# A change to a kernel

A Trainium2 kernel in Tile. Each change is traced through the code before it is run; then its result is given, and at the end why.

## The inputs

From the reference program:

~~~python
D_MODEL = 1024
BATCH = 1
SEQ = 1024
DEPTH = 1
GRID_W = 64
CTX_LEN = 256
EPS = 1e-6
GLA_HEADS = 4
GLA_DK = 64
GLA_DV = 128
GLA_QK = GLA_HEADS * GLA_DK
GLA_V = GLA_HEADS * GLA_DV
GLA_RANK = 16
GLA_TAU = 16.0
GLA_CHUNK = 64
FNET_GROUPS = 4
FNET_GD = 64
FNET_W = FNET_GROUPS * FNET_GD
RG_HEADS = 4
RG_HD = 64
RG_W = RG_HEADS * RG_HD
RG_C = 8.0
CONV_W = 4
CONV_LEFT = 1
MIX_W = GLA_V + FNET_W + RG_W
D_FF = -(-8 * D_MODEL // (3 * 256)) * 256
OFF_K = GLA_QK
OFF_V = OFF_K + GLA_QK
OFF_DEC = OFF_V + GLA_V
OFF_OG = OFF_DEC + 2 * GLA_RANK
OFF_F = OFF_OG + GLA_V
OFF_RX = OFF_F + FNET_W
OFF_RG = OFF_RX + RG_W
N_IN = OFF_RG + RG_W
IN_SPLITS = (OFF_K, OFF_V, OFF_DEC, OFF_OG, OFF_F, OFF_RX, OFF_RG)
kernel_name = 'hybrid_gla_fnet_rglru_prefix_dit'
_drawn_inputs = setup_inputs
def setup_inputs(seed: int = 0) -> dict:
    key = jax.random.key(seed)
    ks = jax.random.split(key, 26)
    D = D_MODEL
    def nrm(k, shape, s):
        return jax.random.normal(k, shape, jnp.float32) * s
    u = jax.random.uniform(ks[19], (DEPTH, 2, RG_W), jnp.float32, 0.9, 0.999)
    p = u ** (1.0 / RG_C)
    rg_lam = jnp.log(p) - jnp.log1p(-p)
    return {
        'x': nrm(ks[0], (BATCH, SEQ, D), 1.0),
        'c': nrm(ks[1], (BATCH, D), 1.0),
        'ctx': nrm(ks[2], (BATCH, CTX_LEN, D), 1.0),
        'c_ctx': nrm(ks[3], (D,), 1.0),
        'w_ada': nrm(ks[4], (DEPTH, D, 6 * D), D ** -0.5),
        'b_ada': nrm(ks[5], (DEPTH, 6 * D), 0.01),
        'g_pre_mix': 1.0 + nrm(ks[6], (DEPTH, D), 0.05),
        'g_post_mix': 1.0 + nrm(ks[7], (DEPTH, D), 0.05),
        'g_pre_ffn': 1.0 + nrm(ks[8], (DEPTH, D), 0.05),
        'g_post_ffn': 1.0 + nrm(ks[9], (DEPTH, D), 0.05),
        'w_in': nrm(ks[10], (DEPTH, D, N_IN), D ** -0.5),
        'w_dec': nrm(ks[11], (DEPTH, 2, GLA_RANK, GLA_QK), GLA_RANK ** -0.5),
        'b_dec': nrm(ks[12], (DEPTH, 2, GLA_QK), 0.1),
        'g_gla': 1.0 + nrm(ks[13], (DEPTH, GLA_DV), 0.05),
        'w_conv': nrm(ks[14], (DEPTH, CONV_W, RG_W), CONV_W ** -0.5),
        'b_conv': nrm(ks[15], (DEPTH, RG_W), 0.01),
        'w_rg_a': nrm(ks[16], (DEPTH, 2, RG_HEADS, RG_HD, RG_HD), RG_HD ** -0.5),
        'b_rg_a': nrm(ks[17], (DEPTH, 2, RG_W), 0.01),
        'w_rg_x': nrm(ks[18], (DEPTH, 2, RG_HEADS, RG_HD, RG_HD), RG_HD ** -0.5),
        'b_rg_x': nrm(ks[20], (DEPTH, 2, RG_W), 0.01),
        'rg_lam': rg_lam,
        'w_out': nrm(ks[21], (DEPTH, MIX_W, D), MIX_W ** -0.5),
        'w_ffn_gate': nrm(ks[22], (DEPTH, D, D_FF), D ** -0.5),
        'w_ffn_up': nrm(ks[23], (DEPTH, D, D_FF), D ** -0.5),
        'w_ffn_down': nrm(ks[24], (DEPTH, D_FF, D), D_FF ** -0.5),
    }
def setup_inputs(seed=0):
    import zlib
    import numpy as np
    out = dict(_drawn_inputs(seed))
    spreads = {}
    factors = {'ctx': 2.971,
     'b_ada': 2.997,
     'b_dec': 6.745,
     'g_gla': 8.0,
     'b_conv': 5.612,
     'b_rg_a': 64.0,
     'b_rg_x': 64.0}
    for name, (base, spread) in spreads.items():
        noise = np.random.default_rng([zlib.crc32(name.encode()), seed]).standard_normal(out[name].shape)
        drawn = base * np.exp(spread * noise) if base else spread * noise
        out[name] = jnp.asarray(drawn.astype(out[name].dtype))
    for name, factor in factors.items():
        out[name] = (out[name] * factor).astype(out[name].dtype)
    return out
~~~

## The kernel

This version passes the check below. Parts that the changes do not touch are left out, as marked.

~~~python
import math
from contextlib import ExitStack
import numpy as np
import concourse.bass as bass
import concourse.tile as tile
from concourse import mybir
from concourse._compat import with_exitstack
F32 = mybir.dt.float32
F32R = mybir.dt.float32r
I32 = mybir.dt.int32
AF = mybir.ActivationFunctionType
ALU = mybir.AluOpType
P = 128
D = 1024
T = 1024
TC = 256
KB = D // P
EPS = 1e-6
DFF = 2816
NFF = DFF // P
TB = T // P
C_Q, C_K, C_V, C_DEC, C_OG, C_F, C_RX, C_RG = 0, 256, 512, 1024, 1056, 1568, 1824, 2080
S_C, S_CC, S_GPM, S_BSH, S_BSC, S_BDEC, S_WCONV, S_BCONV = 0, 8, 16, 24, 32, 40, 44, 52
S_BRA, S_BRX, S_LAM, S_GGLA, S_N = 54, 58, 62, 66, 67
NPG = 43
NHP = 12
@with_exitstack
def tile_trunk(ctx: ExitStack, tc: tile.TileContext, A: dict):
    nc = tc.nc
    V, S, G, PE = nc.vector, nc.scalar, nc.gpsimd, nc.tensor
    pool = ctx.enter_context(tc.tile_pool(name="sb", bufs=1))
    psum = ctx.enter_context(tc.tile_pool(name="ps", bufs=1, space=bass.MemoryType.PSUM))
    dram = ctx.enter_context(tc.tile_pool(name="dr", bufs=1, space=bass.MemoryType.DRAM))
    names = {"pg": set(), "hp": set()}
    def pg(shape=(P, 1024), dt=F32, name="pg"):
        t = pool.tile(list(shape), dt, tag="pg", bufs=NPG, name=name)
        names["pg"].add(t.name)
        return t
    def hp(shape=(P, 512), dt=F32, name="hp"):
        t = pool.tile(list(shape), dt, tag="hp", bufs=NHP, name=name)
        names["hp"].add(t.name)
        return t
    def sm(name, n=1, bufs=24):
        return pool.tile([P, n], F32, tag=f"sm{n}", bufs=bufs, name=name)
    def mm(name="mm"):
        return psum.tile([P, 512], F32, tag="mm", bufs=4, name=name)
    def aux(name="aux"):
        return psum.tile([P, 512], F32, tag="aux", bufs=4, name=name)
    def load(dst, src):
        return nc.sync.dma_start(dst, src)
    DATA = mybir.DependencyInfo(mybir.DependencyClass.NoSync, mybir.DependencyReason.DATA)
    tabled = []
    def act(*a, **k):
        i = S.activation(*a, **k)
        if tabled:
            tc.add_manual_dep(i.ins, tabled[-1].ins.name, DATA, reason="table order")
        tabled.append(i)
        return i
    def mm3(out, lh, ll, rh, rl, start, stop):
        i = PE.matmul(out, lh, rh, start=start, stop=False)
        PE.matmul(out, lh, rl, start=False, stop=False)
        PE.matmul(out, ll, rh, start=False, stop=stop)
        return i
    def split(raw, shape, name="w", eng=None):
        hi = pg(shape, F32R, name + "_hi")
        lo = pg(shape, F32R, name + "_lo")
        S.copy(hi, raw)
        (eng or V).tensor_sub(lo, raw, hi.bitcast(F32))
        return hi, lo
    def fl(ap, d):
        return ap[:, ::-1] if d else ap
    sml = pool.tile([P, S_N], F32, name="sml")
    load(sml, A["smalls"])
    cm = pool.tile([P, 6, P], F32, name="cm")
    ident, wmask, Cd, Sd, ones = (cm[:, i, :] for i in range(5))
    sel = cm[:, 5, 0:8]
# ... lines 77 to 83 left out
    def rstd(ss, n, name="rs", cols=1):
        t = sm(name + "t", cols)
        V.tensor_scalar(t, ss, 1.0 / n, EPS, op0=ALU.mult, op1=ALU.add)
        r = sm(name, cols)
        G.tensor_tensor(out=r, in0=t, in1=mhalf.to_broadcast([P, cols]), op=ALU.pow)
        return r
    s32 = pool.tile([P, KB, 32], F32, name="s32")
# ... lines 91 to 100 left out
    NS = 9
# ... lines 102 to 105 left out
    V.tensor_mul(sp, sp, w_)
    V.tensor_scalar(y_, lam, -1.0, 0.0, op0=ALU.mult, op1=ALU.max)
    V.tensor_add(sp, sp, y_)
    sp2, sm4 = sm("sp2", 4), sm("sm4", 4)
    V.tensor_scalar_mul(sp2, sp, 2.0)
    V.tensor_scalar_mul(sm4, sp, -4.0)
    ada_ps = mm("ada_ps")
    def ada_k(k):
        for i in range(2):
            raw = pg(name="ada_raw")
            load(raw, A["w_ada"][k * P:(k + 1) * P, i * D:(i + 1) * D])
            for j in range(2):
                q = 32 * (2 * i + j)
                PE.matmul(ada_ps[q:q + 32, :], s32[:, k, :], raw[:, j * 512:(j + 1) * 512], start=k == 0, stop=k == KB - 1)
    Acol = pool.tile([P, KB, 2], F32, name="Acol")
    Bcol = pool.tile([P, KB, 2], F32, name="Bcol")
    def row_block(src, r0):
        xb = pg(name="xb")
        load(xb, src[r0:r0 + P, :])
        return xb
    def norm(xb):
        junk = pool.tile([P, 1024], mybir.dt.bfloat16, tag="junk", bufs=1, name="junk")
        ss = sm("ss")
        S.activation(junk, xb, AF.Square, accum_out=ss)
        r = rstd(ss, D)
        V.tensor_scalar_mul(xb, xb, r)
    def transposed(blocks):
        n = len(blocks) * P
        per = 512 // n
        for k0 in range(0, KB, per):
            ps = aux("xT_ps")
            for i in range(per):
                for j, xb in enumerate(blocks):
                    PE.transpose(ps[:, i * n + j * P:i * n + (j + 1) * P], xb[:, (k0 + i) * P:(k0 + i + 1) * P], ident)
            for i in range(per):
                yield k0 + i, ps[:, i * n:(i + 1) * n]
    def modulate(kps, which, hi_of, lo_of):
        for kk, ps in kps:
            f = hp((P, ps.shape[1]), name="xT")
            S.activation(f, ps, AF.Identity, bias=Bcol[:, kk, which:which + 1], scale=Acol[:, kk, which:which + 1])
            V.tensor_copy(hi_of(kk), f)
            V.tensor_sub(lo_of(kk), f, hi_of(kk).bitcast(F32))
    ada_k(0)
    ada_k(1)
    load(cm, A["cmat"])
    cb = [row_block(A["ctx"], i * P) for i in range(2)]
    for k in range(2, KB):
        ada_k(k)
    for xb in cb:
        norm(xb)
    cT = list(transposed(cb))
    ada_sb = hp(name="ada_sb")
    S.copy(ada_sb, ada_ps)
    pc = mm("ada_pc")[:, 0:32].rearrange("p (m j i) -> p m j i", j=4, i=2)
    for m in range(4):
        PE.matmul(pc[:, m], ada_sb[:, m * P:(m + 1) * P], sel, start=True, stop=True)
    pcv = pc.rearrange("p m j i -> p j m i")
    def col8(c0):
        return sml[:, c0:c0 + 8].rearrange("p (j m) -> p j m", j=2).unsqueeze(3).to_broadcast([P, 2, 4, 2])
    Av, Bv = (t.rearrange("p (j m) i -> p j m i", j=2) for t in (Acol, Bcol))
    V.tensor_add(Av, pcv[:, 2:4], col8(S_BSC))
    V.scalar_tensor_tensor(Av, Av, 1.0, col8(S_GPM), op0=ALU.add, op1=ALU.mult)
    V.tensor_add(Bv, pcv[:, 0:2], col8(S_BSH))
    def w_T(c0, n=P):
        raw = pg((P, KB, n), name="wraw")
        load(raw, A["w_in"][:, c0:c0 + n].rearrange("(k p) n -> p k n", p=P))
        return split(raw, (P, KB, n))
    def z_c(w, ev):
        hi, lo = w
        ps = mm("zc")[:, 0:TC]
        for k in range(KB):
            mm3(ps, hi[:, k, :], lo[:, k, :], hc[0][k // 4][:, k % 4, :], hc[1][k // 4][:, k % 4, :], k == 0, k == KB - 1)
        ev(ps)
    def z_T(w, ev, halves=(0, 1)):
        hi, lo = w
        for h in halves:
            ps = mm("z")
            for k in range(KB):
                mm3(ps, hi[:, k, :], lo[:, k, :], hl[0][h][k // 2][:, k % 2, :], hl[1][h][k // 2][:, k % 2, :], k == 0, k == KB - 1)
            ev(ps, h)
    def w_N_load(cols):
        n = sum(w for _, w in cols)
        per = 1024 // n
        raws = []
        for k0 in range(0, KB, per):
            kn = min(per, KB - k0)
            raw = pg((P, kn, n), name="wraw")
            o = 0
            for c0, w in cols:
                load(raw[:, :, o:o + w], A["w_in"][k0 * P:(k0 + kn) * P, c0:c0 + w].rearrange("(k p) n -> p k n", p=P))
                o += w
            raws.append(raw)
        return raws
    def w_N_split(raws, eng=None):
        out = []
        for raw in raws:
            hi, lo = split(raw, raw.shape, eng=eng)
            out += [(hi[:, k, :], lo[:, k, :]) for k in range(raw.shape[1])]
        return out
    def w_N(cols):
        return w_N_split(w_N_load(cols))
    def z_N(w, n, ev, blocks, c=False):
        ps, i = None, 0
        for m in blocks:
            if i == 0:
                ps = mm("zn")
            o = ps[:, i * n:(i + 1) * n]
            for k in range(KB):
                if c:
                    lh, ll = (hc[s][k // 4][:, k % 4, m * P:(m + 1) * P] for s in range(2))
                else:
                    lh, ll = (hl[s][m // 4][k // 2][:, k % 2, (m % 4) * P:(m % 4 + 1) * P] for s in range(2))
                mm3(o, lh, ll, w[k][0], w[k][1], k == 0, k == KB - 1)
            i += 1
            if n > 256 or i == 2:
                ev(ps[:, 0:i * n].rearrange("p (i n) -> p i n", i=i), m - i + 1)
                i = 0
    w_v = [w_N_split(w_N_load([(C_V, 256), (C_DEC, 32)]), G)]
    xb0 = [row_block(A["x"], i * P) for i in range(2)]
    hc = [[pg((P, 4, TC), F32R, f"hc{s}{i}") for i in range(2)] for s in range(2)]
    for t in hc[0] + hc[1]:
        names["pg"].discard(t.name)
    modulate(cT, 1, lambda kk: hc[0][kk // 4][:, kk % 4, :], lambda kk: hc[1][kk // 4][:, kk % 4, :])
    w_k = [w_T(C_K)]
    xb0 += [row_block(A["x"], i * P) for i in range(2, 4)]
    wdec = hp(name="wdec")
    load(wdec, A["wdec"])
    w_k.append(w_T(C_K + P))
    w_rx = [w_T(C_RX)]
    for xb in xb0:
        norm(xb)
    hl = [[[pg((P, 2, 512), F32R, name=f"hl{s}{h}") for _ in range(4)] for h in range(2)] for s in range(2)]
    zdec = pg(name="zdec")
    G.memset(zdec, 0.0)
    zdec_c = hp((P, TC), name="zdec_c")
    G.memset(zdec_c, 0.0)
    vN = [[None] * 2 for _ in range(2)]
    vNc = [hp((P, 2, 256), name="vNc") for _ in range(2)]
    zdt = hp((P, TB, 32), name="zdt")
    def z_v0(blocks, c=False):
        def ev(ps, m):
            S.copy(vNc[0][:, m, :] if c else vN[0][m // 4][:, m % 4, :], ps[:, 0, 0:256])
            V.tensor_copy(zdt[:, m, :], ps[:, 0, 256:288])
        z_N(w_v[0], 288, ev, blocks, c)
        tp = aux("dec_tr")
        for i, m in enumerate(blocks):
            PE.transpose(tp[0:32, i * P:(i + 1) * P], zdt[:, m, :], ident)
        n = len(blocks) * P
        V.tensor_copy(zdec_c[0:32, :] if c else zdec[0:32, blocks[0] * P:blocks[0] * P + n], tp[0:32, 0:n])
    def z_v1(blocks, c=False):
        z_N(w_v[1], 256, lambda ps, m: S.copy(vNc[1] if c else vN[1][m // 4][:, m % 4:m % 4 + 2, :], ps), blocks, c)
    z_v0([0, 1], True)
    cx = pg((P, 4, TC), name="cx")
    kTc, uTc = cx[:, 0:2, :], cx[:, 2:4, :]
    z_c(w_k[0], lambda ps: S.copy(kTc[:, 0, :], ps))
    z_c(w_k[1], lambda ps: S.copy(kTc[:, 1, :], ps))
    w_rx.append(w_T(C_RX + P))
    def conv(ps, o, blk, n, L):
        zx = hp(name="zx")
        S.copy(zx[:, 0:n], ps)
        z = zx[:, 0:n].rearrange("p (r l) -> p r l", l=L)
        o = o.rearrange("p (r l) -> p r l", l=L)
        w = [sml[:, S_WCONV + 2 * j + blk:][:, 0:1] for j in range(4)]
        S.activation(o, ps.rearrange("p (r l) -> p r l", l=L), AF.Identity, scale=w[1], bias=sml[:, S_BCONV + blk:][:, 0:1])
        V.scalar_tensor_tensor(o[:, :, 1:], z[:, :, :L - 1], w[0], o[:, :, 1:], op0=ALU.mult, op1=ALU.add)
        V.scalar_tensor_tensor(o[:, :, :L - 1], z[:, :, 1:], w[2], o[:, :, :L - 1], op0=ALU.mult, op1=ALU.add)
        V.scalar_tensor_tensor(o[:, :, :L - 2], z[:, :, 2:], w[3], o[:, :, :L - 2], op0=ALU.mult, op1=ALU.add)
    def mod_half(h, xb):
        modulate(transposed(xb), 0, lambda kk: hl[0][h][kk // 2][:, kk % 2, :], lambda kk: hl[1][h][kk // 2][:, kk % 2, :])
    mod_half(0, xb0)
    xb1 = [row_block(A["x"], i * P) for i in range(4, 8)]
    for xb in xb1:
        norm(xb)
    for blk in range(2):
        z_c(w_rx[blk], lambda ps: conv(ps, uTc[:, blk, :], blk, TC, TC))
    kT = [pg(name="kT") for _ in range(2)]
    uT = [pg(name="uT") for _ in range(2)]
    def z_k(p, h):
        z_T(w_k[p], lambda ps, h: S.copy(kT[p][:, h * 512:(h + 1) * 512], ps), (h,))
    def z_rx(blk, h):
        z_T(w_rx[blk], lambda ps, h: conv(ps, uT[blk][:, h * 512:(h + 1) * 512], blk, 512, 64), (h,))
    la_c = pg((P, 2, 2, TC), name="la_c")
    la = [[pg(name="la") for d in range(2)] for p in range(2)]
    def decays(items):
        todo = []
        for dst, zd, p, d, w in items:
            ps = aux("dec_ps")
            PE.matmul(ps[:, 0:w], wdec[:, d * 256 + p * P:d * 256 + (p + 1) * P], zd[:, 0:w], start=True, stop=True)
            bias = sml[:, S_BDEC + 2 * d + p:][:, 0:1]
            e = hp(name="la_e")[:, 0:w]
            S.activation(e, ps[:, 0:w], AF.Abs, bias=bias)
            V.tensor_scalar(dst, ps[:, 0:w], bias, 0.0, op0=ALU.add, op1=ALU.min)
            act(e, e, AF.Exp, scale=-1.0)
            todo.append((e, dst))
        for e, dst in todo:
            act(e, e, AF.Ln, bias=1.0)
            V.tensor_sub(dst, dst, e)
    def decays_l(h):
        decays([(la[p][d][:, h * 512:(h + 1) * 512], zdec[:, h * 512:(h + 1) * 512], p, d, 512) for p in range(2) for d in range(2)])
    s_ctx = [[None] * 2 for _ in range(2)]
    sc = hp((P, 4, P), name="s_ctx")
    PD = [(p, d) for p in range(2) for d in range(2)]
    def ctx_exp(p, d):
        b = hp(name="b_c")[:, 0:TC]
        fb, fa = fl(b, d), fl(la_c[:, p, d, :], d)
        for i in range(2):
            V.tensor_tensor_scan(fb[:, i * P:(i + 1) * P], ones, fa[:, i * P:(i + 1) * P], 0.0 if i == 0 else fb[:, P - 1:P],
                                 op0=ALU.mult, op1=ALU.add)
        bl = sm("bl_c")
        V.tensor_scalar_mul(bl, b[:, (0 if d else TC - 1):][:, 0:1], 1.0 / 16)
        act(b, b, AF.Exp, bias=bl, scale=-1.0 / 16)
        V.tensor_mul(b, b, kTc[:, p, :])
        return b
    def ctx_tr(b):
        ps = aux("ctx_tr")
        for i in range(2):
            PE.transpose(ps[:, i * P:(i + 1) * P], b[:, i * P:(i + 1) * P], ident)
        kw = hp((P, 2, P), name="kw_c")
        V.tensor_copy(kw, ps[:, 0:TC].rearrange("p (i n) -> p i n", i=2))
        return kw
    def ctx_state(p, d, kw):
        st = aux("ctx_st")
        for h in range(2):
            for i in range(2):
                PE.matmul(st[h * 64:(h + 1) * 64, 0:P], kw[:, i, h * 64:(h + 1) * 64], vNc[p][:, i, h * P:(h + 1) * P],
                          start=i == 0, stop=i == 1)
        s_ctx[p][d] = sc[:, 2 * p + d, :]
        V.tensor_copy(s_ctx[p][d], st[:, 0:P])
    Ex, Kt, St = [[None] * 2 for _ in range(2)], [[None] * 2 for _ in range(2)], [[None] * 2 for _ in range(2)]
    def gla_exp(p, d):
# ... lines 336 to 346 left out
        act(gs, gs, AF.Exp, scale=1.0 / 16)
        ca = bv[:, :, 64:128] if d else bv[:, :, 0:64]
        V.tensor_sub(ca, ca, fl(bA, d).unsqueeze(2).to_broadcast([P, 8, 64]))
        K = pg(name="Kt")
        act(K, b, AF.Exp, scale=-1.0 / 16)
        act(b, b, AF.Exp, scale=1.0 / 16)
# ... lines 353 to 356 left out
    def order(q):
        return range(4 * q, min(4 * q + 4, 7))
    def gla_kT(p, d, q):
        tr = aux("k_tr")
        w = len(order(q)) * P
        for i, m in enumerate(order(q)):
            n = (7 - m) if d else m
            last = PE.transpose(tr[:, i * P:(i + 1) * P], Kt[p][d][:, n * P:(n + 1) * P], ident)
        kn = hp(name="kn")
        S.copy(kn[:, 0:w], tr[:, 0:w])
        return kn, last
# ... lines 368 to 387 left out
    def gla_states(p):
        gs = [gla_exp(p, d) for d in range(2)]
        kn = {}
        for q in range(2):
            for d in range(2):
                kn[q, d], mid = gla_kT(p, d, q)
        tp = [None] * 2
        for q in range(2):
            for d in range(2):
                tp[d] = gla_kv(p, d, q, kn[q, d], gs[d], tp[d])
        return mid
    qT = []
    def z_q(p, h):
        if h == 0:
            qT.append(pg(name="qT"))
        z_T(w_q[p], lambda ps, h: S.mul(qT[p][:, h * 512:(h + 1) * 512], ps, 0.125), (h,))
    imask = pool.tile([P, P], I32, name="imask")
    load(imask, A["imask"])
    on = [[None] * 2 for _ in range(2)]
    def gla_block(p, n):
        cs = slice(n * P, (n + 1) * P)
        qq = [qp[:, 2 * (n % 2) + d, :] for d in range(2)]
        for d in range(2):
            for h in range(2):
                r = slice(h * 64, (h + 1) * 64)
                (G if d else V).tensor_mul(qq[d][r, h * P:(h + 1) * P], qT[p][r, cs], Ex[p][d][r, cs])
        at = aux("attn")
        for d in range(2):
            mark = PE.matmul(at[:, d * 256:(d + 1) * 256], Kt[p][d][:, cs], qq[d], start=True, stop=True)
        am = hp((P, 2, P), name="am")
        atv = at.rearrange("p (d h i) -> p d h i", d=2, h=2)
        V.tensor_mul(am, atv[:, 0], wmask.unsqueeze(1).to_broadcast([P, 2, P]))
        V.copy_predicated(am, imask.unsqueeze(1).to_broadcast([P, 2, P]), atv[:, 1])
        o = aux("o")
        for h in range(2):
            oc = o[:, h * P:(h + 1) * P]
            for d in range(2):
                PE.matmul(oc, qq[d][:, h * P:(h + 1) * P], St[p][d][:, (7 - n) if d else n, :], start=d == 0, stop=False)
            PE.matmul(oc, am[:, h, :], vN[p][n // 4][:, n % 4, h * P:(h + 1) * P], start=False, stop=True)
        ss = sm("oss", 2)
        jk = pool.tile([P, P], mybir.dt.bfloat16, tag="jk", bufs=1, name="jk")
        for h in range(2):
            S.activation(jk, o[:, h * P:(h + 1) * P], AF.Square, accum_out=ss[:, h:h + 1])
        r = rstd(ss, P, "ors", 2)
        if n % 4 == 0:
            on[p][n // 4] = pg((P, 4, 256), name="on")
        for h in range(2):
            V.tensor_scalar_mul(on[p][n // 4][:, n % 4, h * P:(h + 1) * P], o[:, h * P:(h + 1) * P], r[:, h:h + 1])
        return mark
    def rg_gate(dst, u, blk, d, g, n):
        i4 = 2 * d + blk
        for h in range(0, n, 512):
            w = min(512, n - h)
            ps = aux("gate_ps")
            PE.matmul(ps[:, 0:w], gates[:, d * 4 + g * 2 + blk, :], u[:, h:h + w], start=True, stop=True)
            act(dst[:, h:h + w], ps[:, 0:w], AF.Tanh, bias=hb[:, g * 4 + i4:][:, 0:1], scale=0.5)
    def rg_decay(a, tr, blk, d):
        i4 = 2 * d + blk
        act(a, tr, AF.Exp, bias=sm4[:, i4:i4 + 1], scale=sm4[:, i4:i4 + 1])
        act(tr, tr, AF.Tanh, bias=sp2[:, i4:i4 + 1], scale=sp2[:, i4:i4 + 1])
    def rg_input(a, tr, ti):
        act(tr, tr, AF.Sqrt)
        V.scalar_tensor_tensor(tr, a, 1.0, tr, op0=ALU.add, op1=ALU.mult)
        V.scalar_tensor_tensor(ti, ti, 0.5, tr, op0=ALU.mult, op1=ALU.mult)
# ... lines 452 to 468 left out
    def rg_gates(blk, d):
        tr, ti, a = pg(name="tr"), pg(name="ti"), pg(name="a")
        rg_gate(tr, uT[blk], blk, d, 0, T)
        rg_gate(ti, uT[blk], blk, d, 1, T)
        rg_decay(a, tr, blk, d)
        V.scalar_tensor_tensor(ti, ti, 1.0, uT[blk], op0=ALU.add, op1=ALU.mult)
        return a, tr, ti
    def rg_scan(blk, d, part):
        a, tr, ti = part
        rg_input(a, tr, ti)
        V.tensor_tensor_scan(fl(a, d), fl(a, d), fl(ti, d), h0[:, 2 * d + blk:][:, 0:1], op0=ALU.mult, op1=ALU.add)
        if d == 0:
            hR.append(a)
        else:
            G.tensor_add(hR[blk], hR[blk], a)
    def ada_row(c0, fn):
        acc = pg(name="ada_acc")
        G.memset(acc, 0.0)
# ... lines 487 to 503 left out
        rows.append(row)
    def times_row(src, plus):
        def fn(dst, ps, h):
            g = hp(name="g_row")
            load(g, A[src][h * 512:(h + 1) * 512].partition_broadcast(P))
            V.scalar_tensor_tensor(dst, ps, plus, g, op0=ALU.add, op1=ALU.mult)
        return fn
    rows = []
    sh2 = sm("sh2", KB)
    def all_rows():
        yield from ada_row(2 * D, times_row("g_post_mix", 0.0))
        yield from ada_row(4 * D, times_row("g_pre_ffn", 1.0))
        yield from ada_row(3 * D, None)
    row_steps = all_rows()
    def ada_step(n=1):
        for _ in range(n):
            next(row_steps, None)
    vN[0][0] = pg((P, 4, 256), name="vN")
# ... lines 522 to 525 left out
    for blk in range(2):
        z_rx(blk, 0)
    vN[0][1] = pg((P, 4, 256), name="vN")
# ... lines 529 to 537 left out
    for blk in range(2):
# ... lines 539 to 541 left out
        vN[1][i] = pg((P, 4, 256), name="vN")
# ... lines 543 to 570 left out
    def z_f(blk, h):
        z_T(w_f[blk], lambda ps, h: S.copy(zf[blk][:, h * 512:(h + 1) * 512], ps), (h,))
# ... lines 573 to 585 left out
    rg_scan(0, 0, part)
    with tc.issue_after(mark[0].ins):
        z_f(1, 1)
    mark += [gla_block(1, n) for n in range(2, 4)]
    part = rg_gates(0, 1)
    mark += [gla_block(1, n) for n in range(4, 6)]
    rg_scan(0, 1, part)
    mark += [gla_block(1, n) for n in range(6, 8)]
    ada_step(4)
    w_rg = [w_T(C_RG)]
    w_rg.append(w_T(C_RG + P))
    yfr = [pg((P, 4, 256), name="yfr") for _ in range(4)]
    def z_rg(blk):
        def ev(ps, h):
            for j in range(2):
                act(yfr[2 * h + j][:, 2 + blk, :], ps[:, j * 256:(j + 1) * 256], AF.Gelu_apprx_tanh)
        z_T(w_rg[blk], ev)
    def y_rg(blk):
        for j in range(4):
            V.tensor_mul(yfr[j][:, 2 + blk, :], yfr[j][:, 2 + blk, :], hR[blk][:, j * 256:(j + 1) * 256])
    def fourier(zf, blk):
# ... lines 607 to 618 left out
        Z = pg((P, 2, 4, P), name="Zcs")
# ... lines 620 to 624 left out
        pc = aux("fc_ps")
# ... lines 626 to 641 left out
        V.tensor_add(yfr[3][:, blk, 0:1], yc[:, 256:257], ys[:, 256:257])
        V.tensor_copy(yfr[2][:, blk, 0:1], cc[:, 0:1])
    z_rg(0)
    w_og = [w_N([(C_OG, 256)])]
    for d in range(2):
        rg_scan(1, d, rg_gates(1, d))
    z_rg(1)
    alt = hp(name="alt")
    load(alt, A["alt"])
    dft = [[pg((P, 2, 512), name="dft") for _ in range(2)] for _ in range(2)]
    for s in range(2):
# ... lines 653 to 657 left out
    for blk in range(2):
        y_rg(blk)
    def z_og(p, blocks):
        def ev(ps, m):
            ge = hp((P, 2, 256), name="sog")
            act(ge, ps, AF.Silu)
            o = on[p][m // 4][:, m % 4:m % 4 + 2, :]
            V.tensor_mul(o, o, ge)
        z_N(w_og[p], 256, ev, blocks)
# ... lines 667 to 669 left out
    def w_o(k):
        raw = pg(name="wo_raw")
        load(raw, A["w_out"][k * P:(k + 1) * P, :])
        wo.append(split(raw, (P, 1024), name="wo"))
# ... lines 674 to 677 left out
    x1d = dram.tile([T, D], F32, name="x1d")
    ggla = sml[:, S_GGLA:S_GGLA + 1]
    hx = []
    seven = {}
    def operand(name):
        seven[name] = [[pg((P, 2, 512), F32R, f"{name}_{s}") for _ in range(2)] for s in range(2)]
    def put(name, n, src):
        cs = slice(n * P, (n + 1) * P)
        for i in range(2):
            hi = seven[name][0][i][:, :, cs]
            S.copy(hi, src[:, 2 * i:2 * i + 2, :])
            V.tensor_sub(seven[name][1][i][:, :, cs], src[:, 2 * i:2 * i + 2, :], hi.bitcast(F32))
    def y_block(n):
        yh, yl = pg((P, KB, P), F32R, "yh"), pg((P, KB, P), F32R, "yl")
        ps = aux("y_tr")
        for k in range(4):
            PE.transpose(ps[:, k * P:(k + 1) * P], on[k // 2][n // 4][:, n % 4, (k % 2) * P:(k % 2 + 1) * P], ident)
        psv = ps.rearrange("p (k n) -> p k n", k=4)
        S.activation(yh[:, 0:4, :], psv, AF.Copy, scale=ggla)
        V.scalar_tensor_tensor(yl[:, 0:4, :], psv, ggla, yh[:, 0:4, :].bitcast(F32), op0=ALU.mult, op1=ALU.subtract)
        fr = yfr[n // 2][:, :, (n % 2) * P:(n % 2 + 1) * P]
        S.copy(yh[:, 4:8, :], fr)
        V.tensor_sub(yl[:, 4:8, :], fr, yh[:, 4:8, :].bitcast(F32))
        return yh, yl
    def ff_load(f, name):
        raw = pg((P, KB, P), name="wf_raw")
        load(raw, A[name][:, f * P:(f + 1) * P].rearrange("(k p) n -> p k n", p=P))
        return raw
# ... lines 706 to 710 left out
    def ff_b1(f):
        b1s[f] = split(g_raw[f], (P, KB, P), name="b1")
    def ff_gate(f):
        g_raw[f] = ff_load(f, "w_gate")
    def ff_up(f):
        u_raw[f] = ff_load(f, "w_up")
    def x_rows(n):
        xr = pg(name="xr")
        load(xr, A["x"][n * P:(n + 1) * P, :])
        return xr
    def x_product(n, between):
        yh, yl = yb[n]
        xr = x_rows(n) if n < TB - 1 else xr7
        tt = []
        ss = sm("oss", 2)
        last = n == TB - 1
        pss = [mm("o_ps") for _ in range(2)]
        def terms(k, h):
            mm3(pss[h], yh[:, k, :], yl[:, k, :], wo[k][0][:, h * 512:(h + 1) * 512], wo[k][1][:, h * 512:(h + 1) * 512],
                k == 0, k == KB - 1)
        if last:
            for k in range(KB):
                for h in range(2):
                    terms(k, h)
        for h in range(2):
            ps = pss[h]
            if not last:
                for k in range(KB):
                    terms(k, h)
            junk = pool.tile([P, 1024], mybir.dt.bfloat16, tag="junk", bufs=1, name="junk")
            S.activation(junk[:, 0:512], ps, AF.Square, accum_out=ss[:, h:h + 1])
            t1 = hp(name="t1")
            V.tensor_mul(t1, ps, gt1[:, h * 512:(h + 1) * 512])
            tt.append(t1)
            if h == 0:
                between()
        if n + 2 < TB:
            yb.append(y_block(n + 2))
        s1 = sm("s1")
        V.tensor_add(s1, ss[:, 0:1], ss[:, 1:2])
        r = rstd(s1, D)
        ss2 = sm("oss", 2)
        junk = pool.tile([P, 1024], mybir.dt.bfloat16, tag="junk", bufs=1, name="junk")
        for h in range(2):
            hs = slice(h * 512, (h + 1) * 512)
            V.scalar_tensor_tensor(xr[:, hs], tt[h], r, xr[:, hs], op0=ALU.mult, op1=ALU.add)
            S.activation(junk[:, hs], xr[:, hs], AF.Square, accum_out=ss2[:, h:h + 1])
        nc.scalar.dma_start(x1d[n * P:(n + 1) * P, :], xr)
        s2 = sm("s2")
        V.tensor_add(s2, ss2[:, 0:1], ss2[:, 1:2])
        r2 = rstd(s2, D)
        xn = pg(name="xn")
        for h in range(2):
            hs = slice(h * 512, (h + 1) * 512)
            V.scalar_tensor_tensor(xn[:, hs], xr[:, hs], r2, sc2[:, hs], op0=ALU.mult, op1=ALU.mult)
        return xn
    def x_transposed(n, xn):
        x = pg((P, KB, P), name="hx")
        for g in range(2):
            ps = aux("x_tr")
            for k in range(4):
                PE.transpose(ps[:, k * P:(k + 1) * P], xn[:, (4 * g + k) * P:(4 * g + k + 1) * P], ident)
            for k in range(4):
                kk = 4 * g + k
                S.activation(x[:, kk, :], ps[:, k * P:(k + 1) * P], AF.Identity, bias=sh2[:, kk:kk + 1])
        hx.append(x)
        if n == 0:
            operand("a11")
            operand("a12")
        if n < 4:
            put("a11", n, x[:, 0:4, :])
            put("a12", n, x[:, 4:8, :])
    def sums(n):
        a11, a12, a21, a22 = hx[n][:, 0:4], hx[n][:, 4:8], hx[n + 4][:, 0:4], hx[n + 4][:, 4:8]
        s1, s2, s3, s4 = (hp((P, 4, P), name=f"s{i}") for i in range(1, 5))
        V.tensor_add(s1, a21, a22)
        V.tensor_sub(s2, s1, a11)
        G.tensor_sub(s3, a11, a21)
        G.tensor_sub(s4, a12, s2)
        if n == 0:
            for name in ("s1", "s2", "s3", "s4", "a22"):
                operand(name)
        put("s1", n, s1)
        put("s2", n, s2)
        put("s3", n, s3)
        put("s4", n, s4)
        put("a22", n, a22)
    xn = None
    for n in range(TB):
        xn = x_product(n, lambda: x_transposed(n - 1, xn) if n else None)
        if n == TB - 3:
            ff_gate(0)
            ff_b1(0)
        if n == TB - 2:
            ff_gate(1)
            ff_b1(1)
            xr7 = x_rows(n + 1)
            sums(0)
            sums(1)
    hd = dram.tile([P, NFF, 2, 512], F32, name="hd")
    fx = {}
    def prod(w, c, name, bank):
        o = seven[name]
        ps = bank("prod")
        for k in range(4):
            mm3(ps, w[0][:, c + k, :], w[1][:, c + k, :], o[0][k // 2][:, k % 2, :], o[1][k // 2][:, k % 2, :], k == 0, k == 3)
        return ps
    def first(f):
        p1, c11 = hp(name="p1"), hp(name="c11")
        S.copy(p1, prod(b1s[f], 0, "a11", mm))
        V.tensor_add(c11, p1, prod(b1s[f], 4, "a12", aux))
        S.activation(c11, c11, AF.Silu)
        fx[f] = p1, c11
    def t_split(f):
        g, u = g_raw.pop(f), u_raw.pop(f)
        ta, tb = pg((P, KB, P), name="ta"), pg((P, KB, P), name="tb")
        V.tensor_sub(ta[:, 0:4], u[:, 0:4], g[:, 0:4])
        V.tensor_sub(ta[:, 4:8], u[:, 4:8], ta[:, 0:4])
        G.tensor_sub(tb[:, 0:4], u[:, 4:8], u[:, 0:4])
        G.tensor_sub(tb[:, 4:8], g[:, 4:8], ta[:, 4:8])
        wa = split(ta, (P, KB, P), name="wa")
        hi, lo = hp((P, 4, P), F32R, "b22h"), hp((P, 4, P), F32R, "b22l")
        S.copy(hi, u[:, 4:8])
        V.tensor_sub(lo, u[:, 4:8], hi.bitcast(F32))
        wb = split(tb, (P, KB, P), name="wb")
        return wa, wb, (hi, lo)
# ... lines 837 to 841 left out
        V.tensor_add(u, u, prod(wa, 4, "s2", aux))
        V.tensor_add(c12, p5, prod(b22, 0, "s4", mm))
# ... lines 844 to 846 left out
        V.tensor_add(u, u, prod(wb, 0, "s3", aux))
        G.tensor_add(p5, p5, u)
        V.tensor_add(c21, u, prod(wb, 4, "a22", mm))
# ... lines 850 to 852 left out
    def keep(f, h, t):
        nc.scalar.dma_start(hd[:, f, h, :], t)
    EARLY = 3
    first(0)
    ff_gate(2)
    ff_b1(2)
    first(1)
    sums(2)
    x_transposed(TB - 1, xn)
    first(2)
    ff_gate(0)
    ff_up(0)
    w = t_split(0)
    sums(3)
    for f in range(1, EARLY):
        ff_gate(f)
        ff_up(f)
# ... lines 870 to 884 left out
    NK = NFF // 2
    LOOK = 4
    H, w1 = {}, {}
    dn_ops = {}
    def h_load(f, j):
        if f not in H:
            H[f] = pg((P, 2, 512), name="h")
        load(H[f][:, j, :], hd[:, f, j, :])
    def w_load(i, j, k, dst=None):
        t = hp(name="wd_raw") if dst is None else dst
        r = (i * NK + k) * P
        load(t, A["w_down"][r:r + P, j * 512:(j + 1) * 512])
        return t
    def halves(raw, name):
        t = pg((P, 2, 512), F32R, name)
        S.copy(t[:, 0, :], raw)
        V.tensor_sub(t[:, 1, :], raw, t[:, 0, :].bitcast(F32))
        return t
# ... lines 903 to 947 left out
    def tok(d, n, name):
        if n % 2 == 0:
            d[n // 2] = pg((P, 2, 512), name=name)
        return d[n // 2][:, n % 2, :]
    def square(t, n):
        junk = pool.tile([P, 1024], mybir.dt.bfloat16, tag="junk", bufs=1, name="junk")
        S.activation(junk[:, 0:512], t, AF.Square, accum_out=ssd[:, n:n + 1])
    def out_rows(n, other, j, t):
# ... lines 956 to 958 left out
        s2 = sm("s2")
        junk = pool.tile([P, 1024], mybir.dt.bfloat16, tag="junk", bufs=1, name="junk")
        S.activation(junk[:, 0:512], t, AF.Square, accum_out=s2)
        (V if n >= 4 else G).tensor_mul(t, t, gt2[:, j * 512:(j + 1) * 512])
        s1 = sm("s1")
# ... lines 964 to 1005 left out
    def prepare():
        s = next(ahead, None)
        if s:
            prep(*s)
    def down():
        banks = None
        LAST = 9
# ... lines 1013 to 1031 left out
    for _ in range(LOOK):
        prepare()
    down()
    def in_order(prefix):
        first, seen = [], set()
        for ins in nc.cur_bb.bb.instructions:
            for o in getattr(ins, "outs", []):
                t = getattr(o, "bass_ap", None)
                nm = t.tensor.name if t is not None else None
                if nm in prefix and nm not in seen:
                    seen.add(nm)
                    first.append(ins)
        for x, y in zip(first, first[1:]):
            if x is not y:
                tc.add_manual_dep(y, x.name, DATA, reason="memory in program order")
# ... lines 1047 to 1049 left out
def _layout(inp):
    f32 = np.float32
    a = {k: np.asarray(v) for k, v in inp.items()}
    def cols(v):
        return np.ascontiguousarray(v.reshape(-1, P).T)
    b_ada = a["b_ada"].reshape(6, D)
    sm = [cols(a["c"]), cols(a["c_ctx"]), cols(a["g_pre_mix"]), cols(b_ada[0]), cols(b_ada[1]), cols(a["b_dec"]),
          cols(a["w_conv"]), cols(a["b_conv"]), cols(a["b_rg_a"]), cols(a["b_rg_x"]), cols(a["rg_lam"]), cols(a["g_gla"])]
    wdec = np.zeros((P, 512), f32)
    for d in range(2):
        wdec[16 * d:16 * d + 16, 256 * d:256 * d + 256] = a["w_dec"][0, d]
    gates = np.zeros((P, 8, P), f32)
    for d in range(2):
        for g, nm in enumerate(("w_rg_a", "w_rg_x")):
            for blk in range(2):
                for h in range(2):
# ... lines 1066 to 1082 left out
    alt = np.tile((1.0 - 2.0 * (t % 2)).astype(f32), (P, 1))
# ... lines 1084 to 1090 left out
def kernel(**inputs):
# ... lines 1092 to 1095 left out
    for name, arr in _layout(inputs).items():
        arr = np.ascontiguousarray(arr)
        arrays["in_" + name] = arr
        aps[name] = nc.dram_tensor("in_" + name, arr.shape, mybir.dt.from_np(arr.dtype), kind="ExternalInput").ap()
    aps["out"] = nc.dram_tensor("out", (T, D), F32, kind="ExternalOutput").ap()
# ... lines 1101 to 1105 left out
~~~

## The check

Each version is built for the chip and then run in the instruction-level simulator with its race detector on. The run must end, and the outputs must be finite and agree with the reference within bounds. A version can fail by a data race, a semaphore race, a deadlock, NaN or inf, wrong values, a read of memory that it has not written, or a refusal by the build. The simulator fills memory that was never written with NaN and refuses most reads of bytes that still belong to an earlier tile. Tile gives a tile its slot at its first write; tiles of one tag take their slots in the order in which the code first writes them, while other ready work may be reordered; a deadlock over slots is found when the kernel is built.

## Change 1, to the kernel above

~~~diff
--- before.py
+++ after.py
@@ -109,14 +109,16 @@
     sp2, sm4 = sm("sp2", 4), sm("sm4", 4)
     V.tensor_scalar_mul(sp2, sp, 2.0)
     V.tensor_scalar_mul(sm4, sp, -4.0)
-    ada_ps = mm("ada_ps")
-    def ada_k(k):
-        for i in range(2):
-            raw = pg(name="ada_raw")
-            load(raw, A["w_ada"][k * P:(k + 1) * P, i * D:(i + 1) * D])
-            for j in range(2):
-                q = 32 * (2 * i + j)
-                PE.matmul(ada_ps[q:q + 32, :], s32[:, k, :], raw[:, j * 512:(j + 1) * 512], start=k == 0, stop=k == KB - 1)
+    def ada_half(h):
+        ps = (aux if h else mm)("ada_ps")
+        for k in range(KB):
+            raw = pg((P, 2, 512), name="ada_raw")
+            load(raw, A["w_ada"][k * P:(k + 1) * P, 0:2 * D].rearrange("p (i n) -> p i n", i=2)[:, :, h * 512:(h + 1) * 512])
+            for i in range(2):
+                for j in range(2):
+                    q = 32 * (2 * i + j)
+                    PE.matmul(ps[q:q + 32, 0:256], s32[:, k, :], raw[:, i, j * 256:(j + 1) * 256], start=k == 0, stop=k == KB - 1)
+        return ps
     Acol = pool.tile([P, KB, 2], F32, name="Acol")
     Bcol = pool.tile([P, KB, 2], F32, name="Bcol")
     def row_block(src, r0):
@@ -142,40 +144,39 @@
     def modulate(kps, which, hi_of, lo_of):
         for kk, ps in kps:
             f = hp((P, ps.shape[1]), name="xT")
-            S.activation(f, ps, AF.Identity, bias=Bcol[:, kk, which:which + 1], scale=Acol[:, kk, which:which + 1])
+            i = S.activation(f, ps, AF.Identity, bias=Bcol[:, kk, which:which + 1], scale=Acol[:, kk, which:which + 1])
             V.tensor_copy(hi_of(kk), f)
             V.tensor_sub(lo_of(kk), f, hi_of(kk).bitcast(F32))
-    ada_k(0)
-    ada_k(1)
+        return i
+    def columns(h, ps):
+        sb = hp((P, 256), name="ada_sb")
+        S.copy(sb, ps[:, 0:256])
+        pc = (aux if h else mm)("ada_pc")[:, 0:16].rearrange("p (m q) -> p m q", q=8)
+        for m in range(2):
+            PE.matmul(pc[:, m], sb[:, m * P:(m + 1) * P], sel, start=True, stop=True)
+        pcv = pc.rearrange("p m (i j w) -> p i j m w", i=2, j=2)
+        def col4(c0):
+            return sml[:, c0 + 4 * h:c0 + 4 * h + 4].rearrange("p (j m) -> p j m", j=2).unsqueeze(3).to_broadcast([P, 2, 2, 2])
+        Av, Bv = (t[:, 4 * h:4 * h + 4, :].rearrange("p (j m) w -> p j m w", j=2) for t in (Acol, Bcol))
+        V.tensor_add(Av, pcv[:, 1], col4(S_BSC))
+        V.scalar_tensor_tensor(Av, Av, 1.0, col4(S_GPM), op0=ALU.add, op1=ALU.mult)
+        V.tensor_add(Bv, pcv[:, 0], col4(S_BSH))
     load(cm, A["cmat"])
     cb = [row_block(A["ctx"], i * P) for i in range(2)]
-    for k in range(2, KB):
-        ada_k(k)
+    ada_ps = ada_half(0)
     for xb in cb:
         norm(xb)
     cT = list(transposed(cb))
-    ada_sb = hp(name="ada_sb")
-    S.copy(ada_sb, ada_ps)
-    pc = mm("ada_pc")[:, 0:32].rearrange("p (m j i) -> p m j i", j=4, i=2)
-    for m in range(4):
-        PE.matmul(pc[:, m], ada_sb[:, m * P:(m + 1) * P], sel, start=True, stop=True)
-    pcv = pc.rearrange("p m j i -> p j m i")
-    def col8(c0):
-        return sml[:, c0:c0 + 8].rearrange("p (j m) -> p j m", j=2).unsqueeze(3).to_broadcast([P, 2, 4, 2])
-    Av, Bv = (t.rearrange("p (j m) i -> p j m i", j=2) for t in (Acol, Bcol))
-    V.tensor_add(Av, pcv[:, 2:4], col8(S_BSC))
-    V.scalar_tensor_tensor(Av, Av, 1.0, col8(S_GPM), op0=ALU.add, op1=ALU.mult)
-    V.tensor_add(Bv, pcv[:, 0:2], col8(S_BSH))
-    def w_T(c0, n=P):
-        raw = pg((P, KB, n), name="wraw")
-        load(raw, A["w_in"][:, c0:c0 + n].rearrange("(k p) n -> p k n", p=P))
-        return split(raw, (P, KB, n))
-    def z_c(w, ev):
+    def w_T_load(c0):
+        raw = pg((P, KB, P), name="wraw")
+        load(raw, A["w_in"][:, c0:c0 + P].rearrange("(k p) n -> p k n", p=P))
+        return raw
+    def w_T(c0):
+        return split(w_T_load(c0), (P, KB, P))
+    def z_c(w, ks, ps):
         hi, lo = w
-        ps = mm("zc")[:, 0:TC]
-        for k in range(KB):
-            mm3(ps, hi[:, k, :], lo[:, k, :], hc[0][k // 4][:, k % 4, :], hc[1][k // 4][:, k % 4, :], k == 0, k == KB - 1)
-        ev(ps)
+        for k in ks:
+            mm3(ps[:, 0:TC], hi[:, k, :], lo[:, k, :], hc[0][k // 4][:, k % 4, :], hc[1][k // 4][:, k % 4, :], k == 0, k == KB - 1)
     def z_T(w, ev, halves=(0, 1)):
         hi, lo = w
         for h in halves:
@@ -220,45 +221,68 @@
             if n > 256 or i == 2:
                 ev(ps[:, 0:i * n].rearrange("p (i n) -> p i n", i=i), m - i + 1)
                 i = 0
-    w_v = [w_N_split(w_N_load([(C_V, 256), (C_DEC, 32)]), G)]
+    raws = w_N_load([(C_V, 256), (C_DEC, 32)])
+    columns(0, ada_ps)
+    hc = [[pg((P, 4, TC), F32R, f"hc{s}{i}") for i in range(2)] for s in range(2)]
+    def mod_c(h):
+        return modulate(cT[4 * h:4 * h + 4], 1, lambda kk: hc[0][kk // 4][:, kk % 4, :], lambda kk: hc[1][kk // 4][:, kk % 4, :])
+    mod_c(0)
+    w_v = [w_N_split(raws, G)]
+    w_k = [w_T(C_K + p * P) for p in range(2)]
+    zvc = [mm("zvc") for _ in range(2)]
+    zkc = [mm("zkc") for _ in range(2)]
+    def ctx_products(ks):
+        for m in range(2):
+            for k in ks:
+                mm3(zvc[m][:, 0:288], *(hc[s][k // 4][:, k % 4, m * P:(m + 1) * P] for s in range(2)), *w_v[0][k], k == 0, k == KB - 1)
+        for p in range(2):
+            z_c(w_k[p], ks, zkc[p])
+    ctx_products(range(4))
+    ada_ps = ada_half(1)
     xb0 = [row_block(A["x"], i * P) for i in range(2)]
-    hc = [[pg((P, 4, TC), F32R, f"hc{s}{i}") for i in range(2)] for s in range(2)]
-    for t in hc[0] + hc[1]:
-        names["pg"].discard(t.name)
-    modulate(cT, 1, lambda kk: hc[0][kk // 4][:, kk % 4, :], lambda kk: hc[1][kk // 4][:, kk % 4, :])
-    w_k = [w_T(C_K)]
+    columns(1, ada_ps)
+    started = mod_c(1)
+    ctx_products(range(4, KB))
+    w_rx_raw = w_T_load(C_RX)
     xb0 += [row_block(A["x"], i * P) for i in range(2, 4)]
-    wdec = hp(name="wdec")
-    load(wdec, A["wdec"])
-    w_k.append(w_T(C_K + P))
-    w_rx = [w_T(C_RX)]
-    for xb in xb0:
-        norm(xb)
+    wdec_raw, wdec = hp(name="wdec_raw"), hp((P, 512), F32R, "wdec")
+    load(wdec_raw, A["wdec"])
+    with tc.issue_after(started.ins):
+        S.copy(wdec, wdec_raw)
+        V.tensor_sub(wdec[32:64, :], wdec_raw[32:64, :], wdec[32:64, :].bitcast(F32))
+        w_rx = [split(w_rx_raw, (P, KB, P))]
+        for xb in xb0:
+            norm(xb)
     hl = [[[pg((P, 2, 512), F32R, name=f"hl{s}{h}") for _ in range(4)] for h in range(2)] for s in range(2)]
-    zdec = pg(name="zdec")
-    G.memset(zdec, 0.0)
-    zdec_c = hp((P, TC), name="zdec_c")
-    G.memset(zdec_c, 0.0)
+    zdec = pg((P, 1024), F32R, name="zdec")
+    zdec_c = hp((P, TC), F32R, name="zdec_c")
     vN = [[None] * 2 for _ in range(2)]
     vNc = [hp((P, 2, 256), name="vNc") for _ in range(2)]
-    zdt = hp((P, TB, 32), name="zdt")
-    def z_v0(blocks, c=False):
-        def ev(ps, m):
-            S.copy(vNc[0][:, m, :] if c else vN[0][m // 4][:, m % 4, :], ps[:, 0, 0:256])
-            V.tensor_copy(zdt[:, m, :], ps[:, 0, 256:288])
-        z_N(w_v[0], 288, ev, blocks, c)
+    def v0_parts(zdt, j, v, ps):
+        S.copy(v, ps[:, 0:256])
+        z, zh = ps[:, 256:288], zdt[:, j, :]
+        V.tensor_copy(zh[:, 0:64].bitcast(F32R).rearrange("p (i n) -> p i n", i=2), z.unsqueeze(1).to_broadcast([P, 2, 32]))
+        V.tensor_sub(zh[:, 64:96], z, zh[:, 0:32])
+    def dec_T(zdt, n, dst):
         tp = aux("dec_tr")
-        for i, m in enumerate(blocks):
-            PE.transpose(tp[0:32, i * P:(i + 1) * P], zdt[:, m, :], ident)
-        n = len(blocks) * P
-        V.tensor_copy(zdec_c[0:32, :] if c else zdec[0:32, blocks[0] * P:blocks[0] * P + n], tp[0:32, 0:n])
+        for i in range(n):
+            PE.transpose(tp[0:96, i * P:(i + 1) * P], zdt[:, i, :], ident)
+        V.tensor_copy(dst, tp[0:96, 0:n * P])
+    def z_v0(blocks):
+        zdt = hp((P, 4, 96), name="zdt")
+        z_N(w_v[0], 288, lambda ps, m: v0_parts(zdt, m - blocks[0], vN[0][m // 4][:, m % 4, :], ps[:, 0, :]), blocks)
+        n = len(blocks)
+        dec_T(zdt, n, zdec[0:96, blocks[0] * P:(blocks[0] + n) * P])
     def z_v1(blocks, c=False):
         z_N(w_v[1], 256, lambda ps, m: S.copy(vNc[1] if c else vN[1][m // 4][:, m % 4:m % 4 + 2, :], ps), blocks, c)
-    z_v0([0, 1], True)
     cx = pg((P, 4, TC), name="cx")
     kTc, uTc = cx[:, 0:2, :], cx[:, 2:4, :]
-    z_c(w_k[0], lambda ps: S.copy(kTc[:, 0, :], ps))
-    z_c(w_k[1], lambda ps: S.copy(kTc[:, 1, :], ps))
+    zdt_c = hp((P, 4, 96), name="zdt")
+    for m in range(2):
+        v0_parts(zdt_c, m, vNc[0][:, m, :], zvc[m])
+    dec_T(zdt_c, 2, zdec_c[0:96, :])
+    for p in range(2):
+        S.copy(kTc[:, p, :], zkc[p][:, 0:TC])
     w_rx.append(w_T(C_RX + P))
     def conv(ps, o, blk, n, L):
         zx = hp(name="zx")
@@ -277,7 +301,9 @@
     for xb in xb1:
         norm(xb)
     for blk in range(2):
-        z_c(w_rx[blk], lambda ps: conv(ps, uTc[:, blk, :], blk, TC, TC))
+        ps = mm("zc")
+        z_c(w_rx[blk], range(KB), ps)
+        conv(ps[:, 0:TC], uTc[:, blk, :], blk, TC, TC)
     kT = [pg(name="kT") for _ in range(2)]
     uT = [pg(name="uT") for _ in range(2)]
     def z_k(p, h):
@@ -290,7 +316,7 @@
         todo = []
         for dst, zd, p, d, w in items:
             ps = aux("dec_ps")
-            PE.matmul(ps[:, 0:w], wdec[:, d * 256 + p * P:d * 256 + (p + 1) * P], zd[:, 0:w], start=True, stop=True)
+            PE.matmul(ps[:, 0:w], wdec[0:96, d * 256 + p * P:d * 256 + (p + 1) * P], zd[0:96, 0:w], start=True, stop=True)
             bias = sml[:, S_BDEC + 2 * d + p:][:, 0:1]
             e = hp(name="la_e")[:, 0:w]
             S.activation(e, ps[:, 0:w], AF.Abs, bias=bias)
@@ -438,7 +464,7 @@
         i4 = 2 * d + blk
         for h in range(0, n, 512):
             w = min(512, n - h)
-            ps = aux("gate_ps")
+            ps = (mm if n == TC else aux)("gate_ps")
             PE.matmul(ps[:, 0:w], gates[:, d * 4 + g * 2 + blk, :], u[:, h:h + w], start=True, stop=True)
             act(dst[:, h:h + w], ps[:, 0:w], AF.Tanh, bias=hb[:, g * 4 + i4:][:, 0:1], scale=0.5)
     def rg_decay(a, tr, blk, d):
@@ -587,12 +613,11 @@
     with tc.issue_after(mark[0].ins):
         z_f(1, 1)
     mark += [gla_block(1, n) for n in range(2, 4)]
+    w_rg = [w_T(C_RG)]
     part = rg_gates(0, 1)
     mark += [gla_block(1, n) for n in range(4, 6)]
     rg_scan(0, 1, part)
     mark += [gla_block(1, n) for n in range(6, 8)]
-    ada_step(4)
-    w_rg = [w_T(C_RG)]
     w_rg.append(w_T(C_RG + P))
     yfr = [pg((P, 4, 256), name="yfr") for _ in range(4)]
     def z_rg(blk):
@@ -642,6 +667,7 @@
         V.tensor_add(yfr[3][:, blk, 0:1], yc[:, 256:257], ys[:, 256:257])
         V.tensor_copy(yfr[2][:, blk, 0:1], cc[:, 0:1])
     z_rg(0)
+    ada_step(4)
     w_og = [w_N([(C_OG, 256)])]
     for d in range(2):
         rg_scan(1, d, rg_gates(1, d))
@@ -681,12 +707,12 @@
     seven = {}
     def operand(name):
         seven[name] = [[pg((P, 2, 512), F32R, f"{name}_{s}") for _ in range(2)] for s in range(2)]
-    def put(name, n, src):
+    def put(name, n, src, eng=V):
         cs = slice(n * P, (n + 1) * P)
         for i in range(2):
             hi = seven[name][0][i][:, :, cs]
             S.copy(hi, src[:, 2 * i:2 * i + 2, :])
-            V.tensor_sub(seven[name][1][i][:, :, cs], src[:, 2 * i:2 * i + 2, :], hi.bitcast(F32))
+            eng.tensor_sub(seven[name][1][i][:, :, cs], src[:, 2 * i:2 * i + 2, :], hi.bitcast(F32))
     def y_block(n):
         yh, yl = pg((P, KB, P), F32R, "yh"), pg((P, KB, P), F32R, "yl")
         ps = aux("y_tr")
@@ -732,6 +758,8 @@
             for k in range(KB):
                 for h in range(2):
                     terms(k, h)
+                if k == 4:
+                    between()
         for h in range(2):
             ps = pss[h]
             if not last:
@@ -742,7 +770,7 @@
             t1 = hp(name="t1")
             V.tensor_mul(t1, ps, gt1[:, h * 512:(h + 1) * 512])
             tt.append(t1)
-            if h == 0:
+            if h == 0 and not last:
                 between()
         if n + 2 < TB:
             yb.append(y_block(n + 2))
@@ -759,7 +787,7 @@
         s2 = sm("s2")
         V.tensor_add(s2, ss2[:, 0:1], ss2[:, 1:2])
         r2 = rstd(s2, D)
-        xn = pg(name="xn")
+        xn = xn7 if last else pg(name="xn")
         for h in range(2):
             hs = slice(h * 512, (h + 1) * 512)
             V.scalar_tensor_tensor(xn[:, hs], xr[:, hs], r2, sc2[:, hs], op0=ALU.mult, op1=ALU.mult)
@@ -770,6 +798,10 @@
             ps = aux("x_tr")
             for k in range(4):
                 PE.transpose(ps[:, k * P:(k + 1) * P], xn[:, (4 * g + k) * P:(4 * g + k + 1) * P], ident)
+            if n >= 8:
+                k4 = slice(4 * g, 4 * g + 4)
+                V.tensor_add(x[:, k4, :], ps.rearrange("p (k t) -> p k t", k=4), sh2[:, k4].unsqueeze(2).to_broadcast([P, 4, P]))
+                continue
             for k in range(4):
                 kk = 4 * g + k
                 S.activation(x[:, kk, :], ps[:, k * P:(k + 1) * P], AF.Identity, bias=sh2[:, kk:kk + 1])
@@ -783,18 +815,25 @@
     def sums(n):
         a11, a12, a21, a22 = hx[n][:, 0:4], hx[n][:, 4:8], hx[n + 4][:, 0:4], hx[n + 4][:, 4:8]
         s1, s2, s3, s4 = (hp((P, 4, P), name=f"s{i}") for i in range(1, 5))
-        V.tensor_add(s1, a21, a22)
-        V.tensor_sub(s2, s1, a11)
-        G.tensor_sub(s3, a11, a21)
-        G.tensor_sub(s4, a12, s2)
         if n == 0:
             for name in ("s1", "s2", "s3", "s4", "a22"):
                 operand(name)
+        V.tensor_add(s1, a21, a22)
         put("s1", n, s1)
+        yield
+        V.tensor_sub(s2, s1, a11)
         put("s2", n, s2)
-        put("s3", n, s3)
+        yield
+        G.tensor_sub(s4, a12, s2)
         put("s4", n, s4)
-        put("a22", n, a22)
+        yield
+        G.tensor_sub(s3, a11, a21)
+        put("s3", n, s3, G)
+        yield
+        put("a22", n, a22, G)
+    def all_of(g):
+        for _ in g:
+            pass
     xn = None
     for n in range(TB):
         xn = x_product(n, lambda: x_transposed(n - 1, xn) if n else None)
@@ -805,8 +844,8 @@
             ff_gate(1)
             ff_b1(1)
             xr7 = x_rows(n + 1)
-            sums(0)
-            sums(1)
+            xn7 = pg(name="xn")
+            all_of(sums(0))
     hd = dram.tile([P, NFF, 2, 512], F32, name="hd")
     fx = {}
     def prod(w, c, name, bank):
@@ -853,17 +892,20 @@
     def keep(f, h, t):
         nc.scalar.dma_start(hd[:, f, h, :], t)
     EARLY = 3
+    all_of(sums(1))
     first(0)
     ff_gate(2)
     ff_b1(2)
     first(1)
-    sums(2)
     x_transposed(TB - 1, xn)
+    all_of(sums(2))
+    s_last = sums(3)
+    next(s_last)
     first(2)
     ff_gate(0)
     ff_up(0)
     w = t_split(0)
-    sums(3)
+    all_of(s_last)
     for f in range(1, EARLY):
         ff_gate(f)
         ff_up(f)
@@ -1057,7 +1099,8 @@
           cols(a["w_conv"]), cols(a["b_conv"]), cols(a["b_rg_a"]), cols(a["b_rg_x"]), cols(a["rg_lam"]), cols(a["g_gla"])]
     wdec = np.zeros((P, 512), f32)
     for d in range(2):
-        wdec[16 * d:16 * d + 16, 256 * d:256 * d + 256] = a["w_dec"][0, d]
+        for i in range(3):
+            wdec[32 * i + 16 * d:32 * i + 16 * d + 16, 256 * d:256 * d + 256] = a["w_dec"][0, d]
     gates = np.zeros((P, 8, P), f32)
     for d in range(2):
         for g, nm in enumerate(("w_rg_a", "w_rg_x")):
~~~

### Trace

1. Hunks, in order.
   - `ada_half(h)` replaces `ada_k`: pg raws `(P, 2, 512)`, one mm or aux bank, 256 columns.
   - `modulate` returns its last activation. `columns(h, ps)` fills half of `Acol`/`Bcol`.
   - `z_c` takes `ks` and a bank. `ctx_products` holds four mm banks over two calls.
   - `hc` stays in `names["pg"]`.
   - `wdec`, `zdec` and `zdec_c` become F32R with 96 used rows. The memsets go, and `zdt` is `(P, 4, 96)` per call.
   - `rg_gate` uses mm for the context. `w_rg[0]` moves earlier and `ada_step(4)` later.
   - `put` takes an engine, `sums` becomes a generator, `between()` runs at k == 4 of the last product, and `xn7` is added.
   - `_layout` writes `w_dec` three times.

2. Ada indices. For h=0, `raw[:, i, j*256:(j+1)*256]` is weight column `i*1024 + j*256`; for h=1, 512 is added. It lands at partitions `32*(2i+j)`, columns 0 to 255. Each (i, j) has its own quadrant, and `start=k == 0` clears only a bank × quadrant, as the Trainium skill's PSUM page states, so the four groups do not clear each other.
   In `columns`, `sb[:, m*P:(m+1)*P]` against `sel` gives eight values ordered (i j w). The target column is `4h + 2j + m`, and 128·(4h+2j+m) equals h·512 + j·256 + m·128. Scale is i=1 (`pcv[:, 1]`, formerly rows 2:4) and shift is i=0. `col4` reads the same four `sml` columns. Values and shapes `[P,2,2,2]` agree.

3. Can the banks deadlock? mm: `ada_ps` and `ada_pc` of half 0 take two slots. `zvc` takes two more, and `zkc` takes those freed by `S.copy(sb, ...)` and the `Bv` add. All four then stay held until `v0_parts` and `S.copy(kTc...)`.
   Printed code in between that needs a bank: `ada_half(1)` and `columns(1)` use aux. aux holds four `xT_ps` from `list(transposed(cb))` (two kk each). `mod_c(0)` consumes kk 0..3 and frees two, exactly what `ada_ps` and `ada_pc` of half 1 take. `mod_c(1)` reads the other two, and neither half waits on the held mm banks. No cycle.

4. Split accumulation. `ctx_products(range(4))` gives start at k=0; `range(4, KB)` gives stop at k=7. Four tiles are four banks, so no start clears another's bits. `mod_c(0)` writes `hc[s][0]` (kk 0..3) before k 0..3 read it; `mod_c(1)` writes `hc[s][1]` before k 4..7. `w_v[0][k]` is flattened from raws of 3+3+2 blocks, so index 7 exists.

5. `hc` joining the order chain: the first writers are `V.tensor_copy` and `V.tensor_sub` inside `mod_c(0)` and `mod_c(1)`, and `in_order` walks instructions in program order. The edges point forward, so they cannot close a cycle alone. Around there few pg tiles live (raws, 6 for `w_v`, 4 for `w_k`, 4 for `hc`, `xb0`), well under 43.
   `issue_after(started.ins)` adds edges only on ScalarE, to an earlier instruction.

6. Decay product. `S.copy(wdec, wdec_raw)` rounds every row; rows 32:64 become raw minus rounded. All three operands of that subtraction start at partition 32.
   `zh[:, 0:64]` holds the rounded z twice and `zh[:, 64:96]` the remainder. After transposition, the 96-row sum is zh·wh + zh·wl + zl·wh, the `mm3` form. `_layout` prints rows `32*i + 16*d`, giving the three copies.
   Does the removed memset leave unwritten rows read? `dec_T` writes `zdec[0:96, ...]` and `zdec_c[0:96, :]`, and the matmul reads `wdec[0:96, ...]` and `zd[0:96, 0:w]`. Rows 96:128 of the z tiles are unread. `V.tensor_sub(zh[:, 64:96], z, zh[:, 0:32])` has one PSUM input, which the Trainium skill's PSUM page permits. `zdt` has four places; a call writes and transposes only its n blocks. An old call with more than four would not have fitted the 512-column `tp`.

7. `rg_gate`: with n == TC the bank is mm, used and drained at once. Its call in `rg_ctx` is left out.
   Moving `w_T(C_RG)` adds two lasting pg tiles before `rg_gates(0, 1)`. A partial count there is hl 16, vN 2, on 3, qT 1, Ex/Kt/St about 6, uT 2, hR 1, zf 2, rows up to 3, w_rg 2, part 3, giving about 41; `on[1][1]` makes 42. Unprinted lines prevent an exact total; no overflow is shown. `ada_step(4)` keeps its count and row order; the printed reader of the rows, `x_product`, comes later.

8. Late pg pressure at `sums(0)`, n=6: wo 16, two rows, yb 2, hx[0..5] 6, a11/a12 8, b1s 4, xr7 1, xn 1 make 40, and 20 operand tiles are wanted. This only moves if the last product releases `wo`.
   Its matmuls write mm banks and first-write no pg tile, so they can run ahead. Does `between()` at k == 4 now block k 5..7? `x_transposed(6)` issues eight transposes into two aux banks. Its `x` waits for a pg slot behind the operands, but the transposes need only `xn` and aux, where four slots exist and earlier users have drained. So terms 5..7 proceed, and wo plus yb free 18: 22 + 20 = 42, within 43.

9. Next, hx[6]. `sums(0)` has freed hx[0] and hx[4], and the transposes free xn: 28 operands, hx 1,2,3,5,6, b1s 4, rows 2, xr7 1 make 40; `xn7` makes 41. Deferring `sums(1)` keeps two more tiles than before but fits. After the product, rows and xr7 go, and `sums(1)` releases two hx before `ff_gate(2)`.

10. Generator order. `sums(0)` needs hx[0], hx[4]; hx reaches index 5 in the n=6 product. `sums(1)` needs hx[5]; `sums(2)` needs hx[6], appended in the n=7 product; `sums(3)` is first advanced after `x_transposed(7)`. `sums(0)` calls `operand` for all five names before its first `put`. s4 is computed after s2. `next(s_last)` stops after s1; `all_of(s_last)` finishes it, so every operand column gets written by the same count of puts.
    hp at that point: three p1/c11 pairs 6, b22 2, s1 and s2 2 make 10, then at most 12. The GpSimd puts touch SBUF only.

11. Remaining: the `n >= 8` branch never runs, since n ends at 7. `xn7` is bound at n=6 and used only when `last`. The lambda reads the previous `xn`, since assignment follows return, and `not last` stops a second `between()`.

12. No fault follows from the printed lines. The riskiest new access is the 96-row decay matmul after the memsets go, closed by `V.tensor_copy(dst, tp[0:96, 0:n * P])` with `zd[0:96, 0:w]`. The residual risk is pg occupancy near 42 of 43 around the early `w_rg` load and the last product, which would be a deadlock. The forecast is a pass.

Verdict before the run: it passes the check (chance of passing: 82 in 100).

### Result

The version passed the check.

## Why change 1 passed

A near version deadlocked:

~~~text
DeadlockException: Deadlock detected!
Tile ada_pc_213 (needed by I-214, InstMatmult from kernel.py::155) is waiting for a slot of tag 'aux' of pool 'ps' (bufs=4); all of that tag's slots are held by xT_ps_182, xT_ps_187, xT_ps_192, xT_ps_197.
If the tiles on a line above must be live at the same time, raise bufs= for their tag or give some of them another tag.
  line 1139, in kernel: with tile.TileContext(nc, schedule_with_timeline_sim=True) as tc:
~~~

From that version to this one (the hunks that bear on the fault; 4 others are left out):

~~~diff
--- before.py
+++ after.py
@@ -111,5 +111,5 @@
     V.tensor_scalar_mul(sm4, sp, -4.0)
     def ada_half(h):
-        ps = aux("ada_ps")
+        ps = (aux if h else mm)("ada_ps")
         for k in range(KB):
             raw = pg((P, 2, 512), name="ada_raw")
@@ -145,11 +145,12 @@
         for kk, ps in kps:
             f = hp((P, ps.shape[1]), name="xT")
-            S.activation(f, ps, AF.Identity, bias=Bcol[:, kk, which:which + 1], scale=Acol[:, kk, which:which + 1])
+            i = S.activation(f, ps, AF.Identity, bias=Bcol[:, kk, which:which + 1], scale=Acol[:, kk, which:which + 1])
             V.tensor_copy(hi_of(kk), f)
             V.tensor_sub(lo_of(kk), f, hi_of(kk).bitcast(F32))
+        return i
     def columns(h, ps):
         sb = hp((P, 256), name="ada_sb")
         S.copy(sb, ps[:, 0:256])
-        pc = aux("ada_pc")[:, 0:16].rearrange("p (m q) -> p m q", q=8)
+        pc = (aux if h else mm)("ada_pc")[:, 0:16].rearrange("p (m q) -> p m q", q=8)
         for m in range(2):
             PE.matmul(pc[:, m], sb[:, m * P:(m + 1) * P], sel, start=True, stop=True)
~~~

The tightest place is the PSUM slots before the first context modulation. `cT = list(transposed(cb))` fills four `aux` banks with `xT_ps`, two column blocks each. Only the activations in `mod_c` read them, and these need `Acol` and `Bcol` from `columns`. So the half-0 `ada_pc` must not need an `aux` slot.

The near version had `pc = aux("ada_pc")`. Its message shows that cycle: `ada_pc_213` waits for `aux`, whose four slots are held by `xT_ps_182`, `xT_ps_187`, `xT_ps_192` and `xT_ps_197`. `pc = (aux if h else mm)("ada_pc")` breaks it.

Half 1 needs the opposite tag. `zvc` and `zkc` hold all four `mm` slots until `v0_parts` and `S.copy(kTc...)` read them after k 4..7, which need `hc[s][1]` and so `columns(1)`. By then `mod_c(0)` has freed two `aux` slots, one for `ada_ps` and one for `ada_pc`. `ada_half`'s tag change is likely not what cured it: the half-0 `ada_ps` is released by `S.copy(sb, ps[:, 0:256])` (alone: not run).

The deciding rule is in the message and the code: `bufs=4` per tag, each slot held until its last reader. Tile finds this while building, so no program would reach a chip.

The trace in hindsight. Step 3 decided it: it counted both tags, four `xT_ps` in `aux`, half 0 in `mm`, and two slots freed by `mod_c(0)` for half 1, which is the real risk. Step 12 ranks the 96-row matmul and the pg count as riskiest, while the near run failed on `aux`.

The sums hold: 41 and 42 in step 7; 40, 22 and 42 in step 8; 40 and 41 in step 9; 12 in step 10. Step 7's total rests partly on left-out lines and an estimate ("about 6"). The pass settles the doubt over pg slots in steps 7 to 9 for the build, and over unwritten rows in step 6 for the simulator.

To carry over. When a change splits a computation whose result releases held PSUM tiles, count for each half and each tag which tiles are held and what their readers wait for. A tile needed to produce that result must not share a tag already full of the tiles it releases.
